# A change to a kernel

A Trainium2 kernel in raw Bass. Each change is traced through the code before it is run; then its result is given, and at the end why.

## The inputs

From the reference program:

~~~python
D_MODEL = 1024
BATCH = 1
SEQ = 512
DEPTH = 2
N_MIXERS = 4
EXPAND = 2
D_INNER = EXPAND * D_MODEL
NORM_EPS = 1e-6
ROPE_THETA = 10000.0
Q_BLOCK = 128
A_HEADS = 16
A_HEAD_DIM = D_INNER // A_HEADS
A_IDX_HEADS = 16
A_IDX_DIM = 64
A_TOPK_MAX = 256
A_SPLITS = (A_HEADS * A_HEAD_DIM, A_HEAD_DIM, A_HEAD_DIM, A_IDX_HEADS * A_IDX_DIM, A_IDX_DIM, A_IDX_HEADS, D_INNER)
B_HEADS = 16
B_HEAD_DIM = D_INNER // B_HEADS
B_CONFIGS = ((128, 1), (512, 4), (2048, 16))
C_HEADS = 8
C_QK_DIM = D_MODEL // C_HEADS
C_V_DIM = D_INNER // C_HEADS
C_CHUNK = 128
C_SPLITS = (C_HEADS * C_QK_DIM, C_HEADS * C_QK_DIM, D_INNER, D_INNER)
D_HEADS = 16
D_K_DIM = D_INNER // D_HEADS
D_V_DIM = D_INNER // D_HEADS
D_CHUNK = 64
kernel_name = "hybrid_dsa_dilated_retnet_hgrn2_trunk"
_drawn_inputs = setup_inputs
def setup_inputs(seed: int = 0) -> dict:
    key = jax.random.key(seed)
    ks = jax.random.split(key, 13)
    a_cols = sum(A_SPLITS)
    c_cols = sum(C_SPLITS)
    na, nb_, nc, nd = (_n_layers_of(m) for m in range(N_MIXERS))
    def w(k, shape, fan_in):
        return jax.random.normal(k, shape, jnp.float32) * (fan_in ** -0.5)
    return {
        "x": jax.random.normal(ks[0], (BATCH, SEQ, D_MODEL), jnp.float32),
        "norm_g": 1.0 + 0.02 * jax.random.normal(ks[1], (DEPTH, D_MODEL), jnp.float32),
        "final_g": 1.0 + 0.02 * jax.random.normal(ks[2], (D_MODEL,), jnp.float32),
        "a_w_in": w(ks[3], (na, D_MODEL, a_cols), D_MODEL),
        "a_w_out": w(ks[4], (na, D_INNER, D_MODEL), D_INNER),
        "b_w_in": w(ks[5], (nb_, D_MODEL, 4 * D_INNER), D_MODEL),
        "b_w_out": w(ks[6], (nb_, D_INNER, D_MODEL), D_INNER),
        "c_w_in": w(ks[7], (nc, D_MODEL, c_cols), D_MODEL),
        "c_w_out": w(ks[8], (nc, D_INNER, D_MODEL), D_INNER),
        "d_w_in": w(ks[9], (nd, D_MODEL, 4 * D_INNER), D_MODEL),
        "d_w_out": w(ks[10], (nd, D_INNER, D_MODEL), D_INNER),
        "hgrn_lb_logits": 0.5 * jax.random.normal(ks[11], (DEPTH, D_INNER), jnp.float32),
    }
def setup_inputs(seed=0):
    import zlib
    import numpy as np
    out = dict(_drawn_inputs(seed))
    spreads = {}
    factors = {'norm_g': 4.63, 'final_g': 2.786}
    for name, (base, spread) in spreads.items():
        noise = np.random.default_rng([zlib.crc32(name.encode()), seed]).standard_normal(out[name].shape)
        drawn = base * np.exp(spread * noise) if base else spread * noise
        out[name] = __import__('jax').numpy.asarray(drawn.astype(out[name].dtype))
    for name, factor in factors.items():
        out[name] = (out[name] * factor).astype(out[name].dtype)
    return out
~~~

## The kernel

This version passes the check below. Parts that the changes do not touch are left out, as marked.

~~~python
from contextlib import ExitStack
import numpy as np
import concourse.bass as bass
from concourse import mybir
F32 = mybir.dt.float32
F32R = mybir.dt.float32r
ALU = mybir.AluOpType
ACT = mybir.ActivationFunctionType
P = 128
D_MODEL, SEQ, D_INNER = 1024, 512, 2048
KT = D_MODEL // P
QB = SEQ // P
HEADS, HEAD_DIM = 16, 128
IDX_HEADS, IDX_DIM = 16, 64
IDX_TILES = IDX_HEADS * IDX_DIM // P
TOP_K = min(256, SEQ // 4)
NORM_EPS = 1e-6
SCALE = HEAD_DIM ** -0.5
IDX_SCALE = IDX_HEADS ** -0.5 * IDX_DIM ** -0.5
NEG = -3e38
CONFIGS = ((128, 1), (512, 4), (2048, 16))
OFF = [P * i * (i + 1) // 2 for i in range(QB)]
COLS = P * QB * (QB + 1) // 2
T_OFF = [0, SEQ, SEQ + 3 * P, SEQ + 5 * P]
LATE_GATES = 2
EARLY_GATES = HEADS - LATE_GATES
G_IK = 0
G_IQ = [1, 2, 3, 6, 7, 8, 9, 10]
G_V, G_K = 5, 11
G_Z = [4] + list(range(12, 12 + EARLY_GATES - 2))
G_Q = [G_Z[-1] + 1] + list(range(G_Z[-1] + 3, G_Z[-1] + 2 + HEADS + LATE_GATES))
G_Z += [G_Q[0] + 1] + G_Q[HEADS:]
G_OUT = [G_Q[-1] + 1, 0]
G_B = G_OUT[0] + HEADS
G_OUT[1] = G_B + 4 * HEADS
TILES = G_OUT[1] + HEADS
SLOTS = 3
N_B = G_OUT[0]
PROJECTIONS = N_B + 4 * HEADS
BANK = [n % 2 for n in range(PROJECTIONS)]
BANK[2:6] = [3, 0, 4, 1]
BANK[N_B:] = [(0, 1, 7)[i % 3] for i in range(4 * HEADS)]
TURN = [BANK[:n].count(BANK[n]) for n in range(PROJECTIONS)]
R_IQ, R_K = 1, 1 + IDX_TILES
R_Q = R_K + 1
R_B = R_Q + HEADS
assert TOP_K == P == 8 * HEADS and T_OFF[-1] + P == COLS
ALL = slice(0, SEQ)
CHOOSING = slice(TOP_K, SEQ)
M_ORDER = (0, 1, 2, 3, 4, 6, 7, 5)
POOL_OUT, DVE_OUT = (2, 4, 6), (0, 1, 3, 5, 7)
POOL_SQUARES = 6
HALVES = (slice(0, SEQ // 2), slice(SEQ // 2, SEQ))
SUM_BANKS, SPREAD_BANKS = (0, 2), (1, 3)
S_BANK, T_BANK = 2, 5
FREE_BLOCKS = (2, 3, 4)
BEGUN_BLOCKS = FREE_BLOCKS + (1,)
IQ_STEPS = range(3, IDX_TILES)
VECTOR_HEADS = range(HEADS, 2 * HEADS - 1)
CUT = OFF[3]
PARTS = (((0, 2, 0, 1), (2, 2, 3, 3)), ((1, 2, 2, 2), (3, 1, 7, 1)), ((2, 2, 5, 3),), ((3, 1, 9, 1),))
def turned_before(n):
    by_vector = sum(x in VECTOR_HEADS for x in range(n))
    return n - by_vector, by_vector
def n_of(g):
    return g if g < G_OUT[0] else g - HEADS
def build(nc, xT, x_rows, gains, weights, rope_tables, dilated_bias, causal_bias, ident_in, outT):
    with ExitStack() as ctx:
        def sb(name, shape, dt=F32):
            return ctx.enter_context(nc.sbuf_tensor(name, shape, dt))
        def sem(name):
            return ctx.enter_context(nc.semaphore(name))
        ps = ctx.enter_context(nc.psum_tensor("ps", [P, 8, SEQ], F32))
# ... lines 74 to 132 left out
        w_hi_ready, w_lo_ready, early_lo_ready, tile_done = (
            sem("w_hi_ready"), sem("w_lo_ready"), sem("early_lo_ready"), sem("tile_done"))
# ... lines 135 to 146 left out
        bank_read = {b: sem(f"bank_read{b}") for b in (0, 1, 3, 4, 7)}
# ... lines 148 to 155 left out
        scores_done, scores_read, exp_done, inv_ready, probs_ready = (
            sem("scores_done"), sem("scores_read"), sem("exp_done"), sem("inv_ready"), sem("probs_ready"))
        blocks_turned, turned_hi_ready, turned_lo_ready = (
            sem("blocks_turned"), sem("turned_hi_ready"), sem("turned_lo_ready"))
        probs_turned, pT_hi_ready, pT_lo_ready, o_done, gated_ready = (
            sem("probs_turned"), sem("pT_hi_ready"), sem("pT_lo_ready"), sem("o_done"), sem("gated_ready"))
# ... lines 162 to 164 left out
        def landed(g):
            return 16 * (g // 2 + 1)
        def hi_count(g):
            return g + 2
        def lo_count(g):
            return g - 1
        def wait_for_tile(eng, g):
            if g < 2:
                eng.wait_ge(early_lo_ready, 3 - g)
            else:
                eng.wait_ge(w_lo_ready, lo_count(g))
# ... lines 176 to 178 left out
            def load_tile(g):
                if g >= 2:
                    wait_for_tile(sp, g - 2)
                sp.dma_start(w_raw[:, g % 2, :], weights[g]).then_inc(w_landed[g % 2], 16)
            def load_rows(i):
                sp.dma_start(rows[:, 2 * i:2 * i + 2, :], x_rows[i]).then_inc(rows_landed[i], 16)
# ... lines 185 to 213 left out
        def _(pe):
            def sum_squares():
                pe.wait_ge(squares_added, KT - 1)
                pe.matmul(ps[:, S_BANK, :], ones[:, :], square_sum[:, :], start=True, stop=True).then_inc(sum_done, 1)
            def sum_last_squares(half):
                added = KT if half == 0 else POOL_SQUARES
                pe.wait_ge(residual_ready, 3 * KT + SUM_BANKS[half] + 1)
                for at in range(added, KT + 1):
# ... lines 222 to 227 left out
                    for i in range(half * QB // 2, (half + 1) * QB // 2):
                        last = pe.matmul(ps[:, SUM_BANKS[half], i:i + 1], of[:, i * P:(i + 1) * P], ones[:, 0:1],
                                         start=(at == added and i % 2 == 0), stop=(at == KT and i % 2 == 1))
                last.then_inc(sum_done, 1)
            def spread_last(half):
                pe.wait_ge(diagonal_ready, QB + (half + 1) * QB // 2)
                tokens = HALVES[half]
                pe.wait_ge(residual_ready, 3 * KT + SPREAD_BANKS[half] + 1)
                pe.matmul(ps[:, SPREAD_BANKS[half], tokens], ones[:, :], square_sum[:, tokens], start=True,
                          stop=True).then_inc(spread_done, 1)
            def spread(bank, diagonals):
                pe.wait_ge(diagonal_ready, diagonals)
                pe.matmul(ps[:, bank, :], ones[:, :], square_sum[:, :], start=True, stop=True).then_inc(spread_done, 1)
            def step(g, at, tokens=ALL):
                k = M_ORDER[at]
                blk = slice(k * P, (k + 1) * P)
# ... lines 244 to 247 left out
                if at == KT - 1:
                    last.then_inc(tile_done, 1)
            def project(g, part=range(KT), tokens=ALL, u_after=None):
                n = n_of(g)
                if 0 in part:
                    if TURN[n]:
                        pe.wait_ge(bank_read[BANK[n]], TURN[n])
                    wait_for_tile(pe, g)
                for at in part:
                    if u_after is not None:
                        pe.wait_ge(u_lo_ready, u_after + at + 1)
                    step(g, at, tokens)
            def turn_iw():
                pe.wait_ge(iwT_ready, 1)
                pe.wait_ge(ident_landed, 16)
                for i in range(1, QB):
                    last = pe.transpose(ps[:, T_BANK, (i - 1) * IDX_HEADS:i * IDX_HEADS],
                                        iwT[:, i * P:(i + 1) * P], ident[0:IDX_HEADS, 0:IDX_HEADS])
                last.then_inc(iw_turned, 1)
            def index_scores(t):
                pe.wait_ge(rope_lo_ready, t + R_IQ + 1)
                if t == 0:
                    pe.wait_ge(rstd_ready, 1)
                    pe.wait_ge(iw_ready, 1)
                    pe.wait_ge(bank_read[3], 1)
                    pe.wait_ge(bank_read[4], 1)
                for s, head in enumerate((first_head, second_head)):
                    for kk, i in enumerate((3, 2, 1)):
# ... lines 276 to 279 left out
                        pe.matmul(out, head[:, t % 2, qs], ik[:, 0, ks], start=True, stop=False)
                        pe.matmul(out, head[:, t % 2, qs], ik[:, 1, ks], start=False, stop=True).then_inc(idx_done, 1)
            def turn_v(g):
                n = n_of(g)
                pe.wait_ge(bank_read[BANK[n]], TURN[n] + 1)
                for j in range(QB):
                    last = pe.transpose(ps[:, T_BANK + 1, j * P:(j + 1) * P], v_f[:, j * P:(j + 1) * P], ident[:, :])
                last.then_inc(v_turned, 1)
            def scores(n, slot, r):
                pe.wait_ge(rope_lo_ready, r + 1)
                for kk, i in enumerate((3, 2, 1, 0)):
                    if n:
                        pe.wait_ge(scores_read, n * QB - QB + (1, 2, 4, 4)[kk])
                    at = 2 * P if i == 0 else 0
                    out = ps[:, S_BANK + max(i, 1) - 1, at:at + (i + 1) * P]
                    qs, ks = slice(i * P, (i + 1) * P), slice(0, (i + 1) * P)
                    pe.matmul(out, q_hi[:, slot, qs], k_hi[:, ks], start=True, stop=False)
                    pe.matmul(out, q_hi[:, slot, qs], k_lo[:, ks], start=False, stop=False)
                    last = pe.matmul(out, q_lo[:, slot, qs], k_hi[:, ks], start=False, stop=True)
                    if i != 1:
                        last.then_inc(scores_done, 1)
            def turn_probs(n):
                pe.wait_ge(probs_ready, n * QB + QB)
                if n:
                    pe.wait_ge(gated_ready, n)
                for b, js in enumerate(((0,), (1,), (2, 3))):
                    for j in js:
                        for i in range(j, QB):
                            at = T_OFF[j] - T_OFF[js[0]] + (i - j) * P
                            src = OFF[i] + j * P
                            last = pe.transpose(ps[:, T_BANK + b, at:at + P], probs[:, src:src + P], ident[:, :])
                    last.then_inc(probs_turned, 1)
            def output_by_parts(n):
                pe.wait_ge(gated_ready, n)
                number = turned_before(n)[1]
                for j, parts in enumerate(PARTS):
                    vs = slice(j * P, (j + 1) * P)
                    for i, count, block, step in parts:
                        pe.wait_ge(turned_lo_ready, 2 * number + (1 if block + (count - 1) * step < 6 else 2))
                        out = ps[:, T_BANK, i * P:(i + count) * P]
                        hi, lo = (t[:, :].rearrange("p (b c) -> p b c", c=P)[:, block:block + (count - 1) * step + 1:step, :]
                                  for t in (pT_hi, pT_lo))
                        pe.matmul(out, v_hi[:, vs], hi, start=(j == 0 and i == 0), stop=False)
                        pe.matmul(out, v_hi[:, vs], lo, start=False, stop=False)
                        last = pe.matmul(out, v_lo[:, vs], hi, start=False, stop=(i + count == QB and j == QB - 1))
                last.then_inc(o_done, 1)
            def output(n):
                for j in range(QB):
                    pe.wait_ge(pT_lo_ready, turned_before(n)[0] * 3 + min(j, 2) + 1)
                    out = ps[:, T_BANK, j * P:SEQ]
                    vs, cols = slice(j * P, (j + 1) * P), slice(T_OFF[j], T_OFF[j] + SEQ - j * P)
                    pe.matmul(out, v_hi[:, vs], pT_hi[:, cols], start=(j == 0), stop=False)
                    pe.matmul(out, v_hi[:, vs], pT_lo[:, cols], start=False, stop=False)
                    last = pe.matmul(out, v_lo[:, vs], pT_hi[:, cols], start=False, stop=(j == QB - 1))
                last.then_inc(o_done, 1)
            def out_block(layer, t, m, tokens, first, final):
                g = G_OUT[layer] + t
                blk = slice(m * P, (m + 1) * P)
                out, hi, lo = ps[:, m, tokens], o_his[t % 4], o_los[t % 4]
                pe.matmul(out, w_hi[:, g % SLOTS, blk], hi[:, tokens], start=first, stop=False)
                pe.matmul(out, w_hi[:, g % SLOTS, blk], lo[:, tokens], start=False, stop=False)
                return pe.matmul(out, w_lo[:, g % SLOTS, blk], hi[:, tokens], start=False, stop=final)
            def wait_for_head(layer, t):
                wait_for_tile(pe, G_OUT[layer] + t)
                pe.wait_ge(o_lo_ready, layer * HEADS + t + 1)
            def out_projection(layer, t):
                wait_for_head(layer, t)
                for m in M_ORDER:
                    if layer and t == 0 and m in BEGUN_BLOCKS:
                        continue
                    if t == 0 and m in bank_read:
                        pe.wait_ge(bank_read[m], BANK[0:N_B + layer * 4 * HEADS].count(m))
                    if t == 0 and m == T_BANK:
                        pe.wait_ge(gated_ready, (layer + 1) * HEADS)
                    end = layer == 1 and t == HEADS - 3
                    last = out_block(layer, t, m, ALL, t == 0, end)
                    if end and m != M_ORDER[-1]:
                        last.then_inc(y_done, 1)
                last.then_inc(tile_done, 1)
            def last_out_projections(layer, tokens, ends):
                for at, m in enumerate(M_ORDER):
                    if layer:
                        pe.wait_ge(residual_ready, (2 if ends else 1) * KT + at + 1)
                    last = out_block(layer, HEADS - 2, m, tokens, layer == 1, False)
                    if ends and m == M_ORDER[-1]:
                        last.then_inc(tile_done, 1)
                    last = out_block(layer, HEADS - 1, m, tokens, False, True)
                    if ends and m == M_ORDER[-1]:
                        last.then_inc(tile_done, 1)
                    else:
                        last.then_inc(y_done, 1)
                    if not ends:
                        continue
                    if layer and at == 4:
                        sum_last_squares(0)
            def head_a(hd):
                query, attend, finish = hd < HEADS + LATE_GATES, 2 <= hd < HEADS + 2, 3 <= hd < HEADS + 3
                if attend:
                    scores(hd - 2, hd % 2, R_Q + hd - 2)
                if query:
                    project(G_Q[hd], range(2 if hd == 3 else 0, KT // 2))
                if finish:
                    output(hd - 3)
                end = KT - 2 if hd == HEADS + 1 else KT
                if query:
                    project(G_Q[hd], range(KT // 2, end))
                if hd == 2:
                    project(G_Q[hd + 1], range(0, 2))
                if attend:
                    turn_probs(hd - 2)
                if end < KT:
                    project(G_Q[hd], range(end, KT))
            def first_head_b():
                project(G_B, u_after=KT)
                project(G_B + 1, range(0, 6))
                sum_squares()
                project(G_B + 1, range(6, KT))
                project(G_B + 2)
                project(G_B + 3)
                turn_v(G_B + 2)
            def head_b(hd):
                n, tile = HEADS + hd - 1, G_B + 4 * hd
                scores(n, 0, R_B + 2 * hd - 1)
                for g in range(tile, tile + 3):
                    project(g)
                project(tile + 3, range(0, 2 if hd == HEADS - 1 else KT))
                output_by_parts(n)
                if hd < HEADS - 1:
                    turn_v(tile + 2)
            def last_head():
                n, tile = 2 * HEADS - 1, G_OUT[1]
                scores(n, 0, R_B + 2 * HEADS - 1)
                turn_v(tile - 2)
                project(tile - 1, range(2, KT))
                wait_for_head(1, 0)
                for m in FREE_BLOCKS:
                    out_block(1, 0, m, ALL, True, False)
                pe.wait_ge(v_lo_ready, HEADS + 1)
                pe.wait_ge(bank_read[7], BANK.count(7))
                turn_probs(n)
                pe.wait_ge(bank_read[1], BANK.count(1))
                out_block(1, 0, 1, ALL, True, False)
                output(n)
            pe.wait_ge(ones_ready, 1)
            pe.wait_ge(early_lo_ready, 1)
            for at in range(KT // 2):
                pe.wait_ge(u_lo_ready, at + 1)
                step(G_IK, at)
            wait_for_tile(pe, G_IQ[0])
            for at in range(KT // 2):
                step(G_IQ[0], at, CHOOSING)
            wait_for_tile(pe, G_IK)
            for at in range(KT // 2, KT):
                pe.wait_ge(u_lo_ready, at + 1)
                step(G_IK, at)
                step(G_IQ[0], at, CHOOSING)
            project(G_IQ[1], tokens=CHOOSING)
            turn_iw()
            project(G_IQ[2], range(0, 5), tokens=CHOOSING)
            spread(S_BANK, QB)
            project(G_IQ[2], range(5, KT), tokens=CHOOSING)
            project(G_Z[0])
            project(G_V)
            index_scores(0)
            for t in IQ_STEPS:
# ... lines 445 to 453 left out
            for z in range(3, EARLY_GATES - 1):
                project(G_Z[z])
            pe.wait_ge(v_lo_ready, 1)
            head_a(0)
            project(G_Z[EARLY_GATES - 1])
            for hd in range(1, HEADS + 3):
                head_a(hd)
            for t in range(HEADS - 2):
                out_projection(0, t)
            for t in (HEADS - 2, HEADS - 1):
                wait_for_head(0, t)
            last_out_projections(0, ALL, True)
            pe.wait_ge(residual_ready, 2)
            first_head_b()
            for hd in range(1, HEADS):
                head_b(hd)
            last_head()
            for t in range(HEADS - 2):
                out_projection(1, t)
            for t in (HEADS - 2, HEADS - 1):
                wait_for_head(1, t)
            for half, tokens in enumerate(HALVES):
                last_out_projections(1, tokens, half == 1)
            spread_last(0)
            sum_last_squares(1)
            spread_last(1)
        @block.scalar
        def _(act):
            def split_w(g):
                act.wait_ge(w_landed[g % 2], landed(g))
                if g >= SLOTS:
                    act.wait_ge(tile_done, g - SLOTS + 1)
                act.activation(w_hi[:, g % SLOTS, :], w_raw[:, g % 2, :], ACT.Copy).then_inc(w_hi_ready, 1)
            def split_u(layer, m):
                act.activation(u_hi[:, m, :], h[:, m, :], ACT.Copy,
                               scale=gain[:, layer * KT + m:layer * KT + m + 1]).then_inc(u_hi_ready, 1)
            def norm():
                for at, m in enumerate(M_ORDER):
                    act.wait_ge(residual_ready, at + 1)
                    split_u(1, m)
                    act.activation(square[:, at, :], h[:, m, :], ACT.Square).then_inc(squares_ready, 1)
                    if at == 5:
                        split_w(G_B + 1)
            def last_norm(half):
                tokens = HALVES[half]
                for at, m in enumerate(M_ORDER):
                    act.wait_ge(residual_ready, (2 + half) * KT + at + 1)
                    act.activation(square[:, at, tokens], h[:, m, tokens], ACT.Square).then_inc(squares_ready, 1)
                    if half and at == 5:
                        last_root(0)
                for at in POOL_OUT:
                    m = M_ORDER[at]
                    act.activation(h[:, m, tokens], h[:, m, tokens], ACT.Copy,
                                   scale=gain[:, 2 * KT + m:2 * KT + m + 1]).then_inc(out_half, 1)
            def last_root(half):
                blocks = slice(half * QB // 2, (half + 1) * QB // 2)
                act.wait_ge(sum_done, 2 + half)
                root(root_turned[:, blocks], ps[:, SUM_BANKS[half], blocks])
            def square_rows(i):
                act.wait_ge(rows_landed[i], 16)
                act.activation(rows[:, 2 * i:2 * i + 2, :], rows[:, 2 * i:2 * i + 2, :], ACT.Square,
                               accum_out=row_sums[:, i:i + 1]).then_inc(rows_summed, 1)
            def root(out, sums):
                act.activation(out, sums, ACT.Sqrt, scale=1.0 / D_MODEL, bias=eps[:, 0:1]).then_inc(root_ready, 1)
            def rope_hi(r, out):
                act.wait_ge(rotated_ready, r + 1)
                act.activation(out, rotated[:, r % 2, :], ACT.Copy).then_inc(rope_hi_ready, 1)
# ... lines 521 to 528 left out
            def relu(t):
                for s in range(2):
                    for kk, i in enumerate((3, 2, 1)):
                        act.wait_ge(idx_done, 6 * t + 3 * s + kk + 1)
                        bank = ps[:, (S_BANK, T_BANK)[s] + i - 1, 0:(i + 1) * P]
                        act.activation(bank, bank, ACT.Relu).then_inc(rel_ready, 1)
            def v_part(vn):
                act.wait_ge(v_turned, vn + 1)
                act.activation(v_hi[:, :], ps[:, T_BANK + 1, :], ACT.Copy).then_inc(v_hi_ready, 1)
            def silu(z, row, g):
                n = n_of(g)
                act.wait_ge(bank_read[BANK[n]], TURN[n] + 1)
                act.activation(gated[:, row, :], z_f[:, :], ACT.Silu).then_inc(silu_ready, 1)
            def exps(n):
                by_tensor, by_vector = turned_before(n)
                if by_vector:
                    act.wait_ge(blocks_turned, by_vector)
                elif by_tensor:
                    act.wait_ge(probs_turned, by_tensor * 3)
                for kk, i in enumerate((3, 2, 1, 0)):
                    act.wait_ge(scores_read, n * QB + kk + 1)
                    cols = slice(OFF[i], OFF[i] + (i + 1) * P)
                    act.activation(probs[:, cols], neg_s[:, cols], ACT.Exp, bias=neg_max[:, i:i + 1], scale=-1.0,
                                   accum_out=den[:, i:i + 1]).then_inc(exp_done, 1)
            def probs_hi(n):
                for b, (at, end) in enumerate(((0, T_OFF[1]), (T_OFF[1], T_OFF[2]), (T_OFF[2], COLS))):
                    act.wait_ge(probs_turned, turned_before(n)[0] * 3 + b + 1)
                    act.activation(pT_hi[:, at:end], ps[:, T_BANK + b, 0:end - at],
                                   ACT.Copy).then_inc(pT_hi_ready, 1)
            def turned_hi(n):
                act.wait_ge(blocks_turned, turned_before(n)[1] + 1)
                act.wait_ge(o_done, n)
                for part in (slice(0, CUT), slice(CUT, COLS)):
                    act.activation(pT_hi[:, part], turned[:, part], ACT.Copy).then_inc(turned_hi_ready, 1)
            def split_o(layer, t):
                act.wait_ge(gated_ready, layer * HEADS + t + 1)
                act.wait_ge(tile_done, G_OUT[layer] + (t - 2 if t < 4 else t - 3))
                act.activation(o_his[t % 4], gated[:, t, :], ACT.Copy).then_inc(o_hi_ready, 1)
            def head_a(hd):
                attend, rope = 2 <= hd < HEADS + 2, 1 <= hd < HEADS + 1
                if 0 < hd < HEADS + LATE_GATES:
                    split_w(G_Q[hd] + 2)
                if attend:
                    exps(hd - 2)
                if rope:
                    rope_hi(R_Q + hd - 1, q_hi[:, (hd - 1) % 2, :])
                if hd > HEADS:
                    z = hd - LATE_GATES - 1
                    silu(z, z, G_Z[z])
                if attend:
                    probs_hi(hd - 2)
            def head_b(hd):
                n, tile, r = HEADS + hd - 1, G_B + 4 * hd, R_B + 2 * hd
                if hd:
                    exps(n)
                    split_w(tile + 2)
                    split_w(tile + 3)
                    turned_hi(n)
                rope_hi(r, q_hi[:, 0, :])
                split_w(tile + 4)
                rope_hi(r + 1, k_hi[:, :])
                split_w(tile + 5)
                if hd < HEADS - 1:
                    silu(n + 1, hd, tile + 3)
                    act.preload_act_table(ACT.Exp)
                    v_part(hd + 1)
                else:
                    exps(n + 1)
                    v_part(hd + 1)
                    split_o(1, 0)
                    silu(n + 1, hd, tile + 3)
                    probs_hi(n + 1)
            def out_projections(layer):
                for t in range(HEADS):
                    if t < HEADS - 2:
                        split_o(layer, t + 2)
                    if t == HEADS - 3:
                        act.preload_act_table(ACT.Sqrt)
                    if G_OUT[layer] + t + 2 < TILES and t < HEADS - 1:
                        split_w(G_OUT[layer] + t + 2)
            act.dma_start(h[:, 0, :], xT[0:P, :]).then_inc(x_landed[0], 16)
            act.dma_start(gain[:, :], gains).then_inc(gain_landed, 16)
            act.preload_act_table(ACT.Sqrt)
            half = D_MODEL // 2
            act.wait_ge(first_half_landed, 16)
            act.activation(w_hi[:, 0, 0:half], w_raw[:, 0, 0:half], ACT.Copy).then_inc(w_hi_ready, 1)
            act.wait_ge(gain_landed, 16)
            for m in (0, 1, 2, 3):
                act.wait_ge(x_landed[m], 16)
# ... lines 618 to 667 left out
            act.preload_act_table(ACT.Exp)
            for hd in range(2, HEADS + 2):
                head_a(hd)
            split_o(0, 0)
            head_a(HEADS + 2)
            split_o(0, 1)
            out_projections(0)
            norm()
            split_w(G_B + 2)
            split_w(G_B + 3)
            act.wait_ge(sum_done, 1)
            root(rstd[:, :], ps[:, S_BANK, :])
            act.preload_act_table(ACT.Exp)
            for hd in range(HEADS):
                head_b(hd)
            split_o(1, 1)
            out_projections(1)
            last_norm(0)
            last_norm(1)
            last_root(1)
            for half in range(2):
                for at in POOL_OUT:
                    m, tokens = M_ORDER[at], HALVES[half]
                    act.wait_ge(out_pool, half * len(POOL_OUT) + POOL_OUT.index(at) + 1)
                    act.dma_start(outT[m * P:(m + 1) * P, tokens], h[:, m, tokens]).then_inc(out_stored, 16)
        @block.vector
        def _(dve):
            def norm():
                for at, m in enumerate(M_ORDER):
                    if at < KT - 1:
                        dve.wait_ge(y_done, at + 1)
                    else:
                        dve.wait_ge(tile_done, G_OUT[0] + HEADS)
                    dve.tensor_tensor(h[:, m, :], ps[:, m, :], h[:, m, :], ALU.add).then_inc(residual_ready, 1)
                    if at:
                        dve.wait_ge(u_hi_ready, KT + at)
                        u_part(1, at - 1)
                dve.wait_ge(u_hi_ready, 2 * KT)
                u_part(1, KT - 1)
            def last_residual(half, at):
# ... lines 708 to 712 left out
                else:
                    dve.wait_ge(tile_done, G_OUT[1] + HEADS)
                dve.tensor_tensor(h[:, m, tokens], ps[:, m, tokens], h[:, m, tokens],
                                  ALU.add).then_inc(residual_ready, 1)
# ... lines 717 to 723 left out
            def last_copy(half):
                dve.wait_ge(spread_done, 2 + half)
                dve.tensor_copy(rstd[:, HALVES[half]], ps[:, SPREAD_BANKS[half], HALVES[half]]).then_inc(rstd_ready, 1)
            def last_scale(half, at):
                m, tokens = M_ORDER[at], HALVES[half]
                dve.scalar_tensor_tensor(out=h[:, m, tokens], in0=h[:, m, tokens],
                                         scalar=gain[:, 2 * KT + m:2 * KT + m + 1], in1=ps[:, SPREAD_BANKS[half], tokens],
                                         op0=ALU.mult, op1=ALU.mult).then_inc(out_dve, 1)
            def u_part(layer, at):
                m = M_ORDER[at]
                dve.scalar_tensor_tensor(out=u_lo[:, m, :], in0=h[:, m, :],
                                         scalar=gain[:, layer * KT + m:layer * KT + m + 1],
                                         in1=u_hi[:, m, :].bitcast(F32), op0=ALU.mult,
                                         op1=ALU.subtract).then_inc(u_lo_ready, 1)
            def split_early(g, part, count):
                dve.wait_ge(w_hi_ready, count)
                dve.tensor_tensor(w_lo[:, g, part], w_raw[:, g, part], w_hi[:, g, part].bitcast(F32),
                                  ALU.subtract).then_inc(early_lo_ready, 1)
            def inverse_of_rows(done):
                dve.wait_ge(root_ready, done)
                dve.reciprocal(inv_turned[:, :], root_turned[:, :]).then_inc(inv_turned_ready, 1)
            def diagonal(blocks):
                for i in blocks:
                    dve.tensor_scalar(square_sum[:, i * P:(i + 1) * P], ident[:, :], inv_turned[:, i:i + 1], None,
                                      ALU.mult).then_inc(diagonal_ready, 1)
            def scale_tables():
                for s in range(2):
                    dve.tensor_tensor(scaled[:, s, :], table[:, s, :], rstd[:, :], ALU.mult).then_inc(tables_scaled, 1)
            def scale_values(g):
                n = n_of(g)
                dve.wait_ge(tile_done, g + 1)
                dve.tensor_tensor(v_f[:, :], ps[:, BANK[n], :], rstd[:, :], ALU.mult).then_inc(bank_read[BANK[n]], 1)
            def scale_gate(z, g):
                n = n_of(g)
                dve.wait_ge(tile_done, g + 1)
                if z:
                    dve.wait_ge(silu_ready, z)
                dve.tensor_tensor(z_f[:, :], ps[:, BANK[n], :], rstd[:, :], ALU.mult).then_inc(bank_read[BANK[n]], 1)
            def first_rope():
                n, half = n_of(G_B), P // 2
                dve.wait_ge(tile_done, G_B + 1)
                dve.tensor_tensor(by_sin[0:half, :], ps[half:P, BANK[n], :], table[half:P, 1, :], ALU.mult)
                dve.tensor_tensor(by_sin[half:P, :], ps[0:half, BANK[n], :], table[0:half, 1, :], ALU.mult)
                dve.tensor_tensor(by_cos[:, :], ps[:, BANK[n], :], table[:, 0, :], ALU.mult).then_inc(
                    bank_read[BANK[n]], 1)
                dve.wait_ge(bank_read[BANK[n]], TURN[n] + 1)
                dve.tensor_tensor(rotated[:, 0, :], by_cos[:, :], by_sin[:, :], ALU.add).then_inc(first_ready, 1)
            def scale_first(rows_of, done):
                dve.wait_ge(first_ready, done)
                dve.tensor_tensor(rotated[rows_of, 0, :], rotated[rows_of, 0, :], rstd[rows_of, :],
                                  ALU.mult).then_inc(rotated_ready, 1)
            def rope(r, g):
                n, half = n_of(g), P // 2
                dve.wait_ge(tile_done, g + 1)
                dve.wait_ge(rotated_ready, r)
                for out, other in ((slice(0, half), slice(half, P)), (slice(half, P), slice(0, half))):
                    dve.tensor_tensor(by_sin[out, :], ps[other, BANK[n], :], scaled[other, 1, :], ALU.mult)
                dve.tensor_tensor(by_cos[:, :], ps[:, BANK[n], :], scaled[:, 0, :], ALU.mult).then_inc(
                    bank_read[BANK[n]], 1)
                dve.wait_ge(bank_read[BANK[n]], TURN[n] + 1)
                dve.wait_ge(rope_lo_ready, r - 1)
                dve.tensor_tensor(rotated[:, r % 2, :], by_cos[:, :], by_sin[:, :],
                                  ALU.add).then_inc(rotated_ready, 1)
            def index_products(g, tokens, parts):
# ... lines 788 to 793 left out
                dve.tensor_tensor(by_cos[rows_of, tokens], ps[rows_of, BANK[n], tokens], table[rows_of, 2, tokens],
                                  ALU.mult).then_inc(bank_read[BANK[n]], 1)
                dve.wait_ge(bank_read[BANK[n]], TURN[n] + 1)
            def index_rope(t):
                r = R_IQ + t
                dve.wait_ge(tile_done, G_IQ[t] + 1)
                dve.wait_ge(rotated_ready, r)
                index_products(G_IQ[t], CHOOSING, 4)
# ... lines 802 to 825 left out
            def mask_scores(n, bias, offset):
                for kk, i in enumerate((3, 2, 1, 0)):
                    if i:
                        if n:
                            dve.wait_ge(exp_done, n * QB + kk + 1 - QB)
                        dve.wait_ge(scores_done, n * 3 + kk + 1)
                    elif n:
                        dve.wait_ge(exp_done, n * QB)
                    at = 2 * P if i == 0 else 0
                    width = (i + 1) * P
                    dve.tensor_tensor_reduce(neg_s[:, OFF[i]:OFF[i] + width],
                                             ps[:, S_BANK + max(i, 1) - 1, at:at + width],
                                             bias[:, offset(i):offset(i) + width], -SCALE, -NEG, ALU.add, ALU.min,
                                             neg_max[:, i:i + 1]).then_inc(scores_read, 1)
            def invert(n):
                dve.wait_ge(exp_done, n * QB + QB)
                dve.reciprocal(inv_den[:, :], den[:, :]).then_inc(inv_ready, 1)
            def turn_blocks(n):
                number = turned_before(n)[1]
                dve.wait_ge(probs_ready, n * QB + QB)
                if number:
                    dve.wait_ge(turned_hi_ready, 2 * number)
                    dve.wait_ge(turned_lo_ready, 2 * number)
                source, target = (t[:, :].rearrange("p (b c) -> p b c", c=P) for t in (probs, turned))
                for rows_at in range(0, P, 32):
                    for cols_at in range(0, P, 32):
                        last = dve.transpose(target[cols_at:cols_at + 32, :, rows_at:rows_at + 32],
                                             source[rows_at:rows_at + 32, :, cols_at:cols_at + 32])
                last.then_inc(blocks_turned, 1)
            def probs_lo(n):
                for b, (at, end) in enumerate(((0, T_OFF[1]), (T_OFF[1], T_OFF[2]), (T_OFF[2], COLS))):
                    dve.wait_ge(pT_hi_ready, turned_before(n)[0] * 3 + b + 1)
                    dve.tensor_tensor(pT_lo[:, at:end], ps[:, T_BANK + b, 0:end - at],
                                      pT_hi[:, at:end].bitcast(F32), ALU.subtract).then_inc(pT_lo_ready, 1)
            def v_part(vn):
                dve.wait_ge(v_hi_ready, vn + 1)
                dve.tensor_tensor(v_lo[:, :], ps[:, T_BANK + 1, :], v_hi[:, :].bitcast(F32),
                                  ALU.subtract).then_inc(v_lo_ready, 1)
            def gate(n, row):
                dve.wait_ge(o_done, n + 1)
                dve.wait_ge(silu_ready, n + 1)
                dve.tensor_tensor(gated[:, row, :], ps[:, T_BANK, :], gated[:, row, :],
                                  ALU.mult).then_inc(gated_ready, 1)
            def split_o(layer, t):
                dve.wait_ge(o_hi_ready, layer * HEADS + t + 1)
                dve.tensor_tensor(o_los[t % 4], gated[:, t, :], o_his[t % 4].bitcast(F32),
                                  ALU.subtract).then_inc(o_lo_ready, 1)
            def head_a(hd):
                attend, roped, finish = 2 <= hd < HEADS + 2, 1 <= hd < HEADS + 1, 3 <= hd < HEADS + 3
                if attend:
                    mask_scores(hd - 2, bias_a, lambda i: OFF[i])
                if roped:
                    rope(R_Q + hd - 1, G_Q[hd - 1])
                if attend:
                    invert(hd - 2)
                if hd > HEADS:
                    z = hd - LATE_GATES - 1
                    scale_gate(z, G_Z[z])
                if finish:
                    gate(hd - 3, hd - 3)
                if attend:
                    probs_lo(hd - 2)
            def head_b(hd):
                n, tile, r = HEADS + hd - 1, G_B + 4 * hd, R_B + 2 * hd
                if hd:
                    mask_scores(n, bias_b, lambda i: SEQ - (i + 1) * P)
                    invert(n)
                    turn_blocks(n)
                    rope(r, tile)
                rope(r + 1, tile + 1)
                scale_values(tile + 2)
                if hd < HEADS - 1:
                    scale_gate(n + 1, tile + 3)
                    if hd:
                        gate(n, hd - 1)
                    v_part(hd + 1)
                else:
                    gate(n, hd - 1)
                    mask_scores(n + 1, bias_b, lambda i: SEQ - (i + 1) * P)
                    invert(n + 1)
                    v_part(hd + 1)
                    split_o(1, 0)
                    scale_gate(n + 1, tile + 3)
                    probs_lo(n + 1)
                    gate(n + 1, hd)
            dve.memset(ones[:, :], 1.0).then_inc(ones_ready, 1)
            dve.memset(eps[:, :], NORM_EPS).then_inc(eps_ready, 1)
            half = D_MODEL // 2
            split_early(0, slice(0, half), 1)
            dve.wait_ge(gain_landed, 16)
            for at in range(KT // 2):
                dve.wait_ge(u_hi_ready, at + 1)
                u_part(0, at)
            split_early(1, slice(0, D_MODEL), 2)
            split_early(0, slice(half, D_MODEL), 3)
            for at in range(KT // 2, KT):
                dve.wait_ge(u_hi_ready, at + 1)
                u_part(0, at)
            dve.wait_ge(tile_done, 1)
            dve.tensor_copy(iwT, ps[64:64 + IDX_HEADS, BANK[0], :]).then_inc(iwT_ready, 1)
            dve.wait_ge(key_table_landed, 16)
            index_products(G_IK, ALL, 2)
# ... lines 928 to 943 left out
            for i in range(1, QB):
                last = dve.tensor_scalar(iw[:, i - 1, :], ps[:, T_BANK, (i - 1) * IDX_HEADS:i * IDX_HEADS],
                                         inv_turned[:, i:i + 1], IDX_SCALE, ALU.mult, ALU.mult)
            last.then_inc(iw_ready, 1)
            index_rope(1)
            scale_gate(0, G_Z[0])
# ... lines 950 to 988 left out
            for hd in range(2, HEADS + 2):
                head_a(hd)
            split_o(0, 0)
            head_a(HEADS + 2)
            for t in range(1, HEADS):
                split_o(0, t)
            norm()
            first_rope()
            dve.wait_ge(root_ready, 2)
            dve.reciprocal(rstd[:, :], rstd[:, :]).then_inc(rstd_ready, 1)
            dve.wait_ge(rstd_ready, 2)
            scale_first(ALL_ROWS, 2)
            scale_tables()
            dve.wait_ge(tables_scaled, 4)
            for hd in range(HEADS):
                head_b(hd)
            for t in range(1, HEADS):
                split_o(1, t)
            for at, m in enumerate(M_ORDER):
                if at < KT - 1:
                    dve.wait_ge(y_done, KT - 1 + at + 1)
                else:
                    dve.wait_ge(tile_done, G_OUT[1] + HEADS - 2)
                dve.tensor_tensor(h[:, m, :], ps[:, m, :], h[:, m, :], ALU.add).then_inc(residual_ready, 1)
            for at in range(KT):
                last_residual(0, at)
            for at in range(KT - 1):
                last_residual(1, at)
            last_inverse(0)
            last_residual(1, KT - 1)
            last_copy(0)
            for at in DVE_OUT[:2]:
# ... lines 1021 to 1028 left out
        def _(pool):
            def split_w(g, moved=0):
                if moved:
                    pool.wait_ge(rope_lo_ready, moved)
                pool.wait_ge(w_hi_ready, hi_count(g))
                pool.tensor_tensor(w_lo[:, g % SLOTS, :], w_raw[:, g % 2, :], w_hi[:, g % SLOTS, :].bitcast(F32),
                                   ALU.subtract).then_inc(w_lo_ready, 1)
# ... lines 1036 to 1054 left out
            def rope_lo(r, hi, lo):
                pool.wait_ge(rope_hi_ready, r + 1)
                pool.tensor_tensor(lo, rotated[:, r % 2, :], hi.bitcast(F32), ALU.subtract).then_inc(rope_lo_ready, 1)
# ... lines 1058 to 1066 left out
            def normalise(n):
                pool.wait_ge(inv_ready, n + 1)
                for i in (3, 2, 1, 0):
                    cols = slice(OFF[i], OFF[i] + (i + 1) * P)
                    pool.tensor_scalar(probs[:, cols], probs[:, cols], inv_den[:, i:i + 1], 1.0, ALU.mult,
                                       ALU.mult).then_inc(probs_ready, 1)
# ... lines 1073 to 1079 left out
            def head_a(hd):
                attend, rope = 2 <= hd < HEADS + 2, 1 <= hd < HEADS + 1
                if 0 < hd < HEADS + LATE_GATES:
                    split_w(G_Q[hd] + 2)
                if attend:
                    normalise(hd - 2)
                if rope:
                    slot = (hd - 1) % 2
                    rope_lo(R_Q + hd - 1, q_hi[:, slot, :], q_lo[:, slot, :])
            def head_b(hd):
                n, tile, r = HEADS + hd - 1, G_B + 4 * hd, R_B + 2 * hd
                if hd:
                    normalise(n)
                    split_w(tile + 2)
                    split_w(tile + 3)
                    turned_lo(n)
                rope_lo(r, q_hi[:, 0, :], q_lo[:, 0, :])
                split_w(tile + 4)
                rope_lo(r + 1, k_hi[:, :], k_lo[:, :])
                split_w(tile + 5)
                if hd == HEADS - 1:
                    normalise(n + 1)
            def out_projections(layer):
                for t in range(HEADS):
                    if G_OUT[layer] + t + 2 < TILES and t < HEADS - 1:
                        split_w(G_OUT[layer] + t + 2)
            pool.memset(score[:, :], 0.0).then_inc(score_zeroed, 1)
            pool.wait_ge(score_zeroed, 1)
            split_w(2)
            split_w(3)
            split_w(4)
            split_w(5)
            low = slice(0, P // 2)
            pool.wait_ge(rope_hi_ready, 1)
            pool.wait_ge(w_lo_ready, lo_count(5))
            pool.tensor_tensor(ik[low, 1, :], rotated[low, 0, :], ik[low, 0, :].bitcast(F32),
                               ALU.subtract).then_inc(ik_lo_ready, 1)
            pool.wait_ge(ik_lo_ready, 1)
            pool.tensor_tensor(ik[P // 2:P, 1, :], rotated[low, 0, :], ik[low, 0, :].bitcast(F32),
# ... lines 1119 to 1123 left out
            for i in range(1, QB):
                last = pool.tensor_copy(score[:, OFF[i] - P + i * P:OFF[i] + i * P], bias_a[:, 0:P])
            last.then_inc(score_zeroed, 1)
            split_w(G_Z[0] + SLOTS)
            index_lo(1, G_Z[0] + SLOTS)
# ... lines 1129 to 1157 left out
ALL_ROWS = slice(0, P)
def rotary_table(rows_per_head, sin):
    dim = 2 * rows_per_head
    freqs = np.float32(10000.0) ** (-np.arange(0, dim, 2, dtype=np.float32) / np.float32(dim))
    angle = np.arange(SEQ, dtype=np.float32)[None, :] * freqs[np.arange(P) % rows_per_head][:, None]
    if not sin:
        return np.cos(angle)
    return np.sin(angle) * np.where(np.arange(P) // rows_per_head % 2 == 0, 1, -1).astype(np.float32)[:, None]
# ... lines 1166 to 1174 left out
def tiles_of(w):
    n = w.shape[1] // P
    return w.reshape(KT, P, n, P).transpose(2, 1, 0, 3).reshape(n, P, D_MODEL)
def kernel(**inputs):
# ... lines 1179 to 1203 left out
    args = [nc.dram_tensor(name, a.shape, mybir.dt.from_np(a.dtype), kind="ExternalInput").ap()
            for name, a in arrays.items()]
    args.append(nc.dram_tensor("outT", (D_MODEL, SEQ), F32, kind="ExternalOutput").ap())
# ... lines 1207 to 1210 left out
~~~

## The check

Each version is built for the chip and then run in the instruction-level simulator with its race detector on. The run must end, and the outputs must be finite and agree with the reference within bounds. A version can fail by a data race, a semaphore race, a deadlock, NaN or inf, wrong values, a read of memory that it has not written, or a refusal by the build. The simulator fills memory that was never written with NaN and refuses most reads of bytes that still belong to an earlier tile.

## Change 1, to the kernel above

~~~diff
--- before.py
+++ after.py
@@ -53,8 +53,8 @@
 HALVES = (slice(0, SEQ // 2), slice(SEQ // 2, SEQ))
 SUM_BANKS, SPREAD_BANKS = (0, 2), (1, 3)
 S_BANK, T_BANK = 2, 5
-FREE_BLOCKS = (2, 3, 4)
-BEGUN_BLOCKS = FREE_BLOCKS + (1,)
+SCORE_BLOCKS, FREE_BLOCKS = (2, 3, 4), (1, 0)
+BEGUN = 3
 IQ_STEPS = range(3, IDX_TILES)
 VECTOR_HEADS = range(HEADS, 2 * HEADS - 1)
 CUT = OFF[3]
@@ -345,12 +345,10 @@
             def out_projection(layer, t):
                 wait_for_head(layer, t)
                 for m in M_ORDER:
-                    if layer and t == 0 and m in BEGUN_BLOCKS:
-                        continue
                     if t == 0 and m in bank_read:
-                        pe.wait_ge(bank_read[m], BANK[0:N_B + layer * 4 * HEADS].count(m))
+                        pe.wait_ge(bank_read[m], BANK[0:N_B].count(m))
                     if t == 0 and m == T_BANK:
-                        pe.wait_ge(gated_ready, (layer + 1) * HEADS)
+                        pe.wait_ge(gated_ready, HEADS)
                     end = layer == 1 and t == HEADS - 3
                     last = out_block(layer, t, m, ALL, t == 0, end)
                     if end and m != M_ORDER[-1]:
@@ -400,26 +398,40 @@
             def head_b(hd):
                 n, tile = HEADS + hd - 1, G_B + 4 * hd
                 scores(n, 0, R_B + 2 * hd - 1)
-                for g in range(tile, tile + 3):
+                for g in range(tile, tile + 4):
                     project(g)
-                project(tile + 3, range(0, 2 if hd == HEADS - 1 else KT))
                 output_by_parts(n)
                 if hd < HEADS - 1:
                     turn_v(tile + 2)
+            def begin_blocks(t, blocks):
+                wait_for_head(1, t)
+                for m in blocks:
+                    out_block(1, t, m, ALL, t == 0, False)
             def last_head():
                 n, tile = 2 * HEADS - 1, G_OUT[1]
                 scores(n, 0, R_B + 2 * HEADS - 1)
                 turn_v(tile - 2)
-                project(tile - 1, range(2, KT))
-                wait_for_head(1, 0)
                 for m in FREE_BLOCKS:
-                    out_block(1, 0, m, ALL, True, False)
+                    pe.wait_ge(bank_read[m], BANK.count(m))
+                begin_blocks(0, FREE_BLOCKS)
+                begin_blocks(1, FREE_BLOCKS)
+                pe.wait_ge(scores_read, 2 * HEADS * QB)
+                begin_blocks(0, SCORE_BLOCKS)
+                begin_blocks(1, SCORE_BLOCKS)
                 pe.wait_ge(v_lo_ready, HEADS + 1)
                 pe.wait_ge(bank_read[7], BANK.count(7))
                 turn_probs(n)
-                pe.wait_ge(bank_read[1], BANK.count(1))
-                out_block(1, 0, 1, ALL, True, False)
+                begin_blocks(2, FREE_BLOCKS)
                 output(n)
+                for t in range(2):
+                    begin_blocks(t, (6, 7))
+                pe.wait_ge(gated_ready, 2 * HEADS)
+                for t in range(2):
+                    out_block(1, t, T_BANK, ALL, t == 0, False).then_inc(tile_done, 1)
+                for m in M_ORDER:
+                    if m not in FREE_BLOCKS:
+                        last = out_block(1, 2, m, ALL, False, False)
+                last.then_inc(tile_done, 1)
             pe.wait_ge(ones_ready, 1)
             pe.wait_ge(early_lo_ready, 1)
             for at in range(KT // 2):
@@ -468,7 +480,7 @@
             for hd in range(1, HEADS):
                 head_b(hd)
             last_head()
-            for t in range(HEADS - 2):
+            for t in range(BEGUN, HEADS - 2):
                 out_projection(1, t)
             for t in (HEADS - 2, HEADS - 1):
                 wait_for_head(1, t)
@@ -562,7 +574,10 @@
                     act.activation(pT_hi[:, part], turned[:, part], ACT.Copy).then_inc(turned_hi_ready, 1)
             def split_o(layer, t):
                 act.wait_ge(gated_ready, layer * HEADS + t + 1)
-                act.wait_ge(tile_done, G_OUT[layer] + (t - 2 if t < 4 else t - 3))
+                if layer and t == 2:
+                    act.wait_ge(scores_done, 2 * HEADS * 3)
+                elif t >= 2:
+                    act.wait_ge(tile_done, G_OUT[layer] + (t - 2 if t < 4 else t - 3))
                 act.activation(o_his[t % 4], gated[:, t, :], ACT.Copy).then_inc(o_hi_ready, 1)
             def head_a(hd):
                 attend, rope = 2 <= hd < HEADS + 2, 1 <= hd < HEADS + 1
@@ -581,6 +596,9 @@
                 n, tile, r = HEADS + hd - 1, G_B + 4 * hd, R_B + 2 * hd
                 if hd:
                     exps(n)
+                    if hd == HEADS - 1:
+                        split_o(1, 0)
+                        split_o(1, 1)
                     split_w(tile + 2)
                     split_w(tile + 3)
                     turned_hi(n)
@@ -593,13 +611,14 @@
                     act.preload_act_table(ACT.Exp)
                     v_part(hd + 1)
                 else:
+                    split_w(tile + 6)
                     exps(n + 1)
                     v_part(hd + 1)
-                    split_o(1, 0)
+                    split_o(1, 2)
                     silu(n + 1, hd, tile + 3)
                     probs_hi(n + 1)
             def out_projections(layer):
-                for t in range(HEADS):
+                for t in range(layer, HEADS):
                     if t < HEADS - 2:
                         split_o(layer, t + 2)
                     if t == HEADS - 3:
@@ -680,7 +699,6 @@
             act.preload_act_table(ACT.Exp)
             for hd in range(HEADS):
                 head_b(hd)
-            split_o(1, 1)
             out_projections(1)
             last_norm(0)
             last_norm(1)
@@ -890,6 +908,9 @@
                 if hd:
                     mask_scores(n, bias_b, lambda i: SEQ - (i + 1) * P)
                     invert(n)
+                    if hd == HEADS - 1:
+                        split_o(1, 0)
+                        split_o(1, 1)
                     turn_blocks(n)
                     rope(r, tile)
                 rope(r + 1, tile + 1)
@@ -900,12 +921,12 @@
                         gate(n, hd - 1)
                     v_part(hd + 1)
                 else:
+                    scale_gate(n + 1, tile + 3)
                     gate(n, hd - 1)
                     mask_scores(n + 1, bias_b, lambda i: SEQ - (i + 1) * P)
                     invert(n + 1)
                     v_part(hd + 1)
-                    split_o(1, 0)
-                    scale_gate(n + 1, tile + 3)
+                    split_o(1, 2)
                     probs_lo(n + 1)
                     gate(n + 1, hd)
             dve.memset(ones[:, :], 1.0).then_inc(ones_ready, 1)
@@ -1002,7 +1023,7 @@
             dve.wait_ge(tables_scaled, 4)
             for hd in range(HEADS):
                 head_b(hd)
-            for t in range(1, HEADS):
+            for t in range(BEGUN, HEADS):
                 split_o(1, t)
             for at, m in enumerate(M_ORDER):
                 if at < KT - 1:
@@ -1098,9 +1119,10 @@
                 rope_lo(r + 1, k_hi[:, :], k_lo[:, :])
                 split_w(tile + 5)
                 if hd == HEADS - 1:
+                    split_w(tile + 6)
                     normalise(n + 1)
             def out_projections(layer):
-                for t in range(HEADS):
+                for t in range(layer, HEADS):
                     if G_OUT[layer] + t + 2 < TILES and t < HEADS - 1:
                         split_w(G_OUT[layer] + t + 2)
             pool.memset(score[:, :], 0.0).then_inc(score_zeroed, 1)
~~~

### Trace

**Step 1. The hunks in order.**
- Constants: `FREE_BLOCKS` becomes (1, 0), `SCORE_BLOCKS` is (2, 3, 4), `BEGUN` is 3.
- `out_projection`: the skip goes, and the first-use waits now fit layer 0 only.
- PE `head_b` and `last_head`: tile+3 is projected whole. Out tiles 0, 1 and 2 of layer 1 are spread over banks 0 to 7, with three `tile_done` increments by hand.
- PE main loop: layer 1 starts at t=3.
- ACT `split_o`: no `tile_done` wait for t<2; `scores_done` 96 for layer 1, t=2.
- ACT `head_b(15)`: `split_o(1,0)` and `(1,1)` after `exps(30)`, `split_w(tile + 6)` before `exps(31)`, `split_o(1,2)` after `v_part`. `out_projections` starts at `layer`.
- DVE: the same splits move, and `scale_gate` precedes `gate`. The tail starts at 3.
- Pool: `split_w(tile + 6)` precedes `normalise(31)`; its loop starts at `layer`.

**Step 2. Numbers.** `G_Z` opens with 4, 12..23. `G_Q` is 24, 26..42. `G_OUT[0]`=43, `G_B`=59, `G_OUT[1]`=123, `TILES`=139. For hd=15, tile=119 and n=30. The B banks (0, 1, 7)[i % 3] give tile 119 bank 0, 120 bank 1, 121 bank 7, 122 bank 0. `turned_before(31)` is (16, 15).

**Step 3. Can the whole `project(122)` stall before `output_by_parts(30)`?** It needs bank 0 after tile 119, which DVE frees in `rope(r, 119)`. DVE reaches that after `mask_scores(30)`, `invert(30)`, the two new splits and `turn_blocks(30)`. The splits wait `o_hi_ready` 17 and 18, which ACT gives right after `exps(30)`. ACT there needs only `gated_ready` 17 and 18, met heads ago. `turn_blocks(30)` needs Pool's `normalise(30)`, which comes first in Pool's head. None of these needs `output_by_parts(30)`. Weight 122 needs `tile_done` 120, meaning tile 119 done, and PE issues that earlier. No cycle.

**Step 4. Weight slots.** Tiles 123, 124, 125 use slots 0, 1, 2. `split_w(125)` waits `tile_done >= 123`, so tile 122, the last user of slot 2, is finished. PE finishes 122 before `scores(31)`, so ACT can reach `exps(31)` after this wait. Pool's `split_w(125)` waits `hi_count(125)`=127, which ACT supplies without `normalise(31)`. The raw load of 125 needs tile 123's low half, which Pool makes two splits before. The two engines then continue with g=126 at t=1, up to 138 at t=13. No tile is skipped or repeated, so `hi_count` and `lo_count` still match. Part of the SP queue is left out, but the tile order it serves is unchanged.

**Step 5. Is `z_f` overwritten by the earlier `scale_gate(31, 122)`?** It waits `silu_ready >= 31`, which ACT's head 14 reaches with `silu(30)`. It also waits `tile_done` 123. ACT's `silu(31)` then waits bank 0's full count. No other writer of `z_f` follows in the printed lines.

**Step 6. Banks 0 and 1 at the start of `last_head`.** PE waits `bank_read[m] >= BANK.count(m)` for both. The last increments are `rope` on tile 120 (bank 1) and `scale_gate` on tile 122 (bank 0). Both precede `gate(30)` on DVE and depend on nothing later on PE. `begin_blocks(0, ...)` starts each bank once, since `t == 0`; t=1 adds. The Trainium skill's PSUM page says a starting matmul clears the written bits of its whole bank over its quadrants. Each block owns a whole bank here, so no other group is cleared.

**Step 7. Banks 2, 3, 4.** Is the score data still being read? `scores_read` rises four per head, so `2 * HEADS * QB` = 128 is the last reduction of `mask_scores(31)`, the i=0 one reading bank 2. DVE reaches it after `gate(30)`, which needs `o_done` 31, issued in `head_b(15)`. `exps(31)` reads `neg_s` in SBUF. This wait replaces the ordering that the late `o_lo_ready` used to give.

**Step 8. Banks 5, 6, 7.** `turn_probs(31)` waits `v_lo_ready` 17 (bank 6), `bank_read[7]` and `gated_ready` 31 (bank 5). `v_turned` counts 1 + 1 + 14 + 1 = 17, so `v_part(16)` can run. `output(31)` waits `pT_lo_ready` 49, 50, 51, so DVE has read banks 5, 6, 7 before `begin_blocks(t, (6, 7))`. Bank 5 holds the head output until `gated_ready >= 32`, the wait printed before its t=0 block.

**Step 9. Does `begin_blocks(2, FREE_BLOCKS)` before `output(31)` deadlock?** It needs `o_lo_ready` 19. ACT's `split_o(1,2)` follows `exps(31)` and `v_part(16)` and waits `scores_done >= 96`; 32 heads give 3 each, so 96 is reached. DVE's split comes before `probs_lo(31)`. Neither waits on a later PE instruction.

**Step 10. Completeness and `tile_done`.** Tiles 0 and 1 each cover 1, 0, 2, 3, 4, 6, 7 and then 5. Tile 2 covers 1 and 0 early and 2, 3, 4, 6, 7, 5 last. Increments give 124, 125, 126. `split_w(126)` waits 124, so slot 0 is free. `split_o(1,4)` waits 124, after every read of `o_his[0]`; `split_o(1,5)` waits 125. At t=13 `y_done` is incremented as before, and `tile_done` reaches 137 for DVE.

**Step 11. The o buffers.** The removed waits for t=0 and 1: in layer 0, ACT has passed `exps(15)`, so `scores(15)` and the tile 40 and 41 projections before it are complete. In layer 1 the previous readers were layer 0's t=12 and 13, finished by tile 56; ACT had waited 118 in head 14. For t=2 the old wait of 123 implied `scores(31)`, since tile 122 then ended after it; the new `scores_done` wait keeps that. The DVE low writes follow the high ones by `o_hi_ready`.

**Step 12. Could `o_his[0..2]` or `o_los[0..2]` share bytes with another buffer?** Their definitions are in the left-out lines, and t=0, t=1 are now written before `turned_hi(30)` and the last rope. Shared storage there would matter, but no printed line shows it. This remains the open risk.

**Step 13. Layer 0 and counts.** `BANK[0:N_B].count(m)` and `gated_ready` 16 equal the old layer 0 values. DVE splits 0, 1, 2 in the head and 3..15 after; ACT does 0, 1, 2 and then 3..15. The `o_hi_ready` and `o_lo_ready` numbers agree.

**Step 14. Forecast.** No printed line gives a cycle, an early write or a lost block. The riskiest new access is the early start of banks 2, 3, 4 and 0, closed by `pe.wait_ge(scores_read, 2 * HEADS * QB)` and the `bank_read` counts. A pass is expected, with the hidden placement of the o buffers as the residual doubt.

Verdict before the run: it passes the check (chance of passing: 83 in 100).

### Result

The version passed the check. It also gave the right result on a Trainium2 chip.

## Why change 1 passed

A near version deadlocked:

~~~text
DeadlockException: Deadlock detected!
simulate(): machine quiescent with 44 timeline(s) still parked — deadlock:
  core 0 I-315: parked on SemWait { wait: SyncWait { sync_type: semaphore, id: 122, ant_name: Some("w_lo_ready"), wait_mode: sem_ge_imm, wait_value: Some(120), wait_reg: None }, receive_overhead_ns: 0 }
  core 0 I-5098: parked on SemWait { wait: SyncWait { sync_type: semaphore, id: 122, ant_name: Some("w_lo_ready"), wait_mode: sem_ge_imm, wait_value: Some(120), wait_reg: None }, receive_overhead_ns: 29 }
~~~

From that version to this one:

~~~diff
--- before.py
+++ after.py
@@ -577,5 +577,5 @@
                 if layer and t == 2:
                     act.wait_ge(scores_done, 2 * HEADS * 3)
-                else:
+                elif t >= 2:
                     act.wait_ge(tile_done, G_OUT[layer] + (t - 2 if t < 4 else t - 3))
                 act.activation(o_his[t % 4], gated[:, t, :], ACT.Copy).then_inc(o_hi_ready, 1)
~~~

The easiest place to break was ACT's last `head_b`. `split_o(1, 0)` and `split_o(1, 1)` now stand before `split_w(tile + 2)`, with tile = 119. In the near version, `else:` made both calls wait on `tile_done`: 123 - 2 = 121 for t=0, and 122 for t=1. A count of 122 means that tile 121 is finished. PE's `project(121)` first waits for `lo_count(121)` = 120 on `w_lo_ready`. Pool's `split_w(121)` waits for `w_hi_ready` 123, which ACT gives only after `split_o(1, 1)`. That is a cycle.

The message shows `w_lo_ready` with wait_value 120 on I-5098 and I-315. Likely these are PE at tile 121 and the SP load of tile 123; the message does not name the engines. The t=0 wait could be met, because tile 120 was split in head 14.

`elif t >= 2:` removes both waits. ACT then needs only `gated_ready` 17 and 18, met long before. The buffers stay safe: their last readers were layer 0's tiles 55 and 56, and ACT had already waited for `tile_done` 118 in `split_w(120)`. The deciding rule comes from the code: an engine runs its own stream in order, so a wait may not need an increment that its own later instruction enables. The simulator pass does not show the chip safe; the stated correct run on the chip is separate evidence.

The trace in hindsight. Step 3 decided it: "ACT there needs only `gated_ready` 17 and 18" is exactly what the near version lacked. Step 11 covered the other side, that the dropped waits were not needed for the buffers: 118 was already waited for. It treated the removal only as an overwrite risk and did not say that keeping the waits would have closed a cycle through `split_w(121)`.

The recount agrees: banks 0, 1, 7, 0 for tiles 119 to 122, `scores_done` 96, `pT_lo_ready` 49 to 51, `tile_done` 124 to 126 and 137.

Step 12 rested on left-out definitions of the o buffers. The clean run with the race detector and the correct chip result give no sign of a harmful overlap on the schedules that ran; other timings are not run.

To carry over. When an operand split is moved ahead of weight splits on the same engine, turn each semaphore value it still waits for into the tile that must be finished, and check that this tile's weights are not split later in that same stream. Before a wait is dropped, find the earlier wait that already covers the buffer's last reader.
